# A change to a kernel

A Trainium2 kernel in raw Bass. Each change is traced through the code before it is run; then its result is given, and at the end why.

## The inputs

From the reference program:

~~~python
D_MODEL = 1024
BATCH = 1
SEQ = 256
DEPTH = 2
N_MIXERS = 4
ALPHA = (2.0 * DEPTH) ** 0.25
BETA = (8.0 * DEPTH) ** -0.25
LN_EPS = 1e-5
NEG_INF = -1e30
TINY = 1e-30
ROPE_THETA = 10000.0
MLSTM_HEADS = 8
MLSTM_QK_DIM = D_MODEL // MLSTM_HEADS // 2
MLSTM_V_DIM = D_MODEL // MLSTM_HEADS
MLSTM_CONV = 4
MLSTM_CHUNK = 64
NSA_HEADS = 16
NSA_KV_HEADS = 4
NSA_HEAD_DIM = D_MODEL // NSA_HEADS
CMP_STRIDE = 16
CMP_BLK = 2 * CMP_STRIDE
SEL_BLK = 64
N_SEL = 16
NSA_WINDOW = 512
NSA_QB = 32
FORCE_SCORE = 1e4
DIL_HEADS = 16
DIL_HEAD_DIM = D_MODEL // DIL_HEADS
DIL_GROUPS = ((128, 1), (512, 4), (2048, 16))
POOL_WINDOWS = (2, 4, 8, 16)
POOL_GROUP = D_MODEL // len(POOL_WINDOWS)
N_EXPERTS = 64
TOP_K = 8
N_EXPERT_GROUPS = 8
TOPK_GROUPS = 4
EXPERT_FF = 256
SHARED_FF = 256
ROUTED_SCALE = 2.5
ROW_BLK = 128
PLE_DIM = 256
kernel_name = "hybrid_mlstm_nsa_dilated_pool_moe"
~~~

The reference program's inputs, by name, type and shape:

~~~text
x: float32 [1, 256, 1024]
p: float32 [2, 1, 256, 256]
ln_g: float32 [2, 2, 1024]
ln_b: float32 [2, 2, 1024]
mlstm_w_in: float32 [1, 1024, 3088]
mlstm_conv: float32 [1, 4, 1024]
mlstm_ig_bias: float32 [1, 8]
mlstm_fg_bias: float32 [1, 8]
mlstm_norm_g: float32 [1, 1024]
mlstm_w_out: float32 [1, 1024, 1024]
nsa_w_in: float32 [1, 1024, 2608]
nsa_cmp_pos_k: float32 [1, 32, 64]
nsa_cmp_pos_v: float32 [1, 32, 64]
nsa_cmp_wk: float32 [1, 32, 64, 64]
nsa_cmp_wv: float32 [1, 32, 64, 64]
nsa_w_out: float32 [1, 1024, 1024]
dil_w_in: float32 [0, 1024, 7168]
dil_w_out: float32 [0, 1024, 1024]
pool_w: float32 [0, 4, 256, 256]
pool_scale: float32 [0, 1024]
router_w: float32 [2, 1024, 64]
router_bias: float32 [2, 64]
exp_w_gate: float32 [2, 64, 1024, 256]
exp_w_up: float32 [2, 64, 1024, 256]
exp_w_down: float32 [2, 64, 256, 1024]
sh_w_gate: float32 [2, 1024, 256]
sh_w_up: float32 [2, 1024, 256]
sh_w_down: float32 [2, 256, 1024]
ple_w: float32 [2, 256, 1024]
ple_gate_w: float32 [2, 1024, 1024]
~~~

## The kernel

This version passes the check below. Parts that the changes do not touch are left out, as marked.

~~~python
from contextlib import ExitStack
import numpy as np
import concourse.bass as bass
from concourse import mybir
F32 = mybir.dt.float32
BF16 = mybir.dt.bfloat16
I32 = mybir.dt.int32
ALU = mybir.AluOpType
ACT = mybir.ActivationFunctionType
AX = mybir.AxisListType
P = 128
D = 1024
T = 256
NT = T // P
KD = D // P
# ... lines 16 to 19 left out
MH, MDK, MDV, MCONV = 8, 64, 128, 4
NH, NG, NDH = 16, 4, 64
NJ = NH // NG
CSTR, CBLK = 16, 32
NCMP = T // CSTR - 1
# ... lines 25 to 27 left out
SLOT = 2048
RING = 12
EPB = 4
CAP = 64
NBLK = T // CAP
# ... lines 33 to 37 left out
    before = [("xT", g) for g in range(4)] + ["logits", "pT", "sh_gate", "sh_up", "xgL", "xgH", "rank"]
    after = [("pw", q) for q in range(4)]
    return [(layer, g) for g in before], [(layer, g) for g in after]
def mlstm_groups():
    heads = [("S", 0)]
    for h in range(MH):
        heads += ([("S", h + 1)] if h + 1 < MH else []) + [("num", h)]
    return ([("x0T", g) for g in range(4)] + ["gates", "convT"] + [("qk", g) for g in range(4)] + ["gateT"]
            + [("B", g) for g in range(4)] + [("v", g) for g in range(4)] + [("o", g) for g in range(4)]
            + heads + [("mT", g) for g in range(4)])
def nsa_groups():
    units = []
    for w in range(NPAIR + 1):
# ... lines 51 to 58 stand in the diff
LOOP_GROUPS = len(BODY_GROUPS)
N_BODIES = NE // EPB
AT, LOOP_AT = {}, []
_n = 0
for _layer, _mixer in enumerate((mlstm_groups(), nsa_groups())):
    _before, _after = tail_groups(_layer)
    for _g in [(_layer, g) for g in _mixer] + _before:
# ... lines 66 to 74 left out
PIECE_LOOP, PIECE_MIX, PIECE_OUT, PIECE_SH, PIECE_PLE = [], [], [], [], []
_n = 0
for _layer in range(DEPTH):
    PIECE_MIX.append(_n)
    _n += PIECES_MIX[_layer]
    PIECE_OUT.append(_n)
    _n += 4
    PIECE_SH.append(_n)
    _n += 3
    PIECE_LOOP.append(_n)
    _n += LOOP_PIECES * N_BODIES
# ... lines 86 to 92 stand in the diff
USED = {}
_rows = 0
ROWS_BEFORE_LOOP = []
for _layer in range(DEPTH):
    _names = ([("qk", g) for g in range(4)] + [("v", g) for g in range(4)] + [("o", g) for g in range(4)] if _layer == 0
              else ["q0", "q1", "q2", "q3", "kc", "vc", "ks", "vs", "kw", "vw"])
    for _j, _g in enumerate(_names):
        USED[PIECE_MIX[_layer] + _j] = ("bank", AT[(_layer, _g)])
    for _j in range(4):
        _rows += 1
        USED[PIECE_OUT[_layer] + _j] = ("rows", _rows)
# ... lines 104 to 106 left out
    USED[PIECE_SH[_layer] + 2] = ("rows", _rows)
    ROWS_BEFORE_LOOP.append(_rows)
    for _i in range(N_BODIES):
        for _j, (_kind, _e) in enumerate(BODY):
# ... lines 111 to 113 left out
    for _j in range(1, 4):
        _rows += 1
        USED[PIECE_PLE[_layer] + _j] = ("rows", _rows)
    USED[PIECE_PLE[_layer] + 4] = ("pg", 4 * (_layer + 1))
CONST_COLS = {}
def constants():
    parts = []
    def add(name, a):
        a = np.asarray(a, np.float32).reshape(P, -1)
        at = sum(x.shape[1] for x in parts)
# ... lines 124 to 141 left out
    half = NDH // 2
# ... lines 143 to 168 left out
        self.eng, self.sem, self.n = eng, semaphore, {}
    def step(self, ins, semaphore=None):
        s = semaphore or self.sem
        self.n[str(s)] = n = self.n.get(str(s), 0) + 1
        ins.then_inc(s, 1)
        self.eng.wait_ge(s, n)
def build(nc, a, out):
    ctx = ExitStack()
    with ctx:
        def sb(name, shape, dt=F32):
            return ctx.enter_context(nc.sbuf_tensor(name, shape, dt))
        sems = {}
        def sem(name):
            if name not in sems:
                sems[name] = ctx.enter_context(nc.semaphore(name))
            return sems[name]
        ring = sb("ring", [P, RING, SLOT])
# ... lines 186 to 190 left out
        bufC = sb("bufC", [P, 2048])
# ... lines 192 to 200 left out
        pT = sb("pT", [P, 2, T])
# ... lines 202 to 224 left out
        conv_in = sb("conv_in", [32, P])
        conv_w = sb("conv_w", [P, 32])
        gbias = sb("gbias", [MH, 2])
        gtok = sb("gtok", [P, 4, MH])
        den2 = sb("den2", [P, 2])
        hmv = sb("hmv", [P, NT, MH, 2])
        hst = sb("hst", [P, 6])
# ... lines 232 to 238 stand in the diff
        nden = sb("nden", [P, NT, NH])
        nmax = sb("nmax", [P, 2, 2, NT])
        ident_bf = sb("ident_bf", [P, P], BF16)
        later_bf = sb("later_bf", [P, P], BF16)
        acc = ctx.enter_context(nc.psum_tensor("acc", [P, NT, D], F32))
        work = [ctx.enter_context(nc.psum_tensor(f"work{b}", [P, 512], F32)) for b in range(NB_WORK)]
        def cst(name):
# ... lines 246 to 248 left out
        landed = [sem(f"landed{s}") for s in range(RING)]
# ... lines 250 to 255 left out
        more = [{n: sem(f"more_{n}{layer}") for n in ("hot", "xg", "xg_read", "gu", "silu", "hid", "turn", "turn_read", "y", "y_read", "own")} for layer in range(DEPTH)]
# ... lines 257 to 267 left out
        def loop_read(eng, layer, g, i, last_body=False):
            b, use = loop_bank(layer, g)
            eng.wait_ge(bank_free[b], i * loop_uses + (use + 1 - (loop_uses if last_body else 0)))
        def full(ins, g):
            return ins.then_inc(bank_full[AT[g] % NB_WORK], 1)
        def wait_full(eng, g):
            eng.wait_ge(bank_full[AT[g] % NB_WORK], AT[g] // NB_WORK + 1)
            return work[AT[g] % NB_WORK]
        def free(ins, g):
            return ins.then_inc(bank_free[AT[g] % NB_WORK], 1)
        def wait_free(pe, g):
            if AT[g] >= NB_WORK:
                pe.wait_ge(bank_free[AT[g] % NB_WORK], AT[g] // NB_WORK)
            return work[AT[g] % NB_WORK]
        def wait_read(eng, g):
            eng.wait_ge(bank_free[AT[g] % NB_WORK], AT[g] // NB_WORK + 1)
        qk = bufA[:].rearrange("p (c t) -> p c t", c=8)
        v_aug = bufB[:].rearrange("p (t h e) -> p t h e", t=NT, h=MH)
        sig_o = bufC[:].rearrange("p (t c) -> p t c", t=NT)
# ... lines 287 to 289 left out
        mixT = bufA[:].rearrange("p (k t) -> p k t", k=KD)
        z_flat = z[:].rearrange("p t c -> p (t c)")
        silu_flat = silu[:].rearrange("p b c -> p (b c)")
        hid_flat = hid[:].rearrange("p b c -> p (b c)")
        def decay(h):
            if h < 5:
                return z_flat[:, 384 * h:384 * (h + 1)]
            if h < 7:
                return silu_flat[:, 384 * (h - 5):384 * (h - 4)]
            return hid_flat[:, 0:384]
        pt_m = [hid_flat[:, 384:768], cw_b[:].rearrange("p e t -> p (e t)")[:, 0:384]]
        cmp_w = [z_flat.rearrange("p (l e) -> p l e", e=NDH), bufD[:].rearrange("p (l e) -> p l e", e=NDH)]
# ... lines 302 to 315 stand in the diff
        def pair_heads(w):
            half, j = w % 8 // 4, w % 4
            return [(2 * half + i) * NJ + j for i in range(2)]
        def head_rows(h):
            g = h // NJ
            return slice((g % 2) * NDH, (g % 2 + 1) * NDH), g // 2, (g // 2) * NJ + h % NJ
        x_part = [bufA[:].bitcast(BF16).rearrange("p (s t d) -> p s t d", s=2, t=NT)[:, s] for s in range(2)]
        x_part.append(bufC[:].bitcast(BF16).rearrange("p (s t d) -> p s t d", s=2, t=NT)[:, 0])
# ... lines 324 to 327 left out
        turned_e = [hid[:, pair, :] for pair in range(2)]
        block = ctx.enter_context(nc.Block())
        @block.sync
        def _(sp):
            def col(w, lo):
                return w.rearrange("(p k) n -> p k n", k=KD)[:, :, lo:lo + 256]
            def row(w, j, k=KD):
                return w.rearrange("(p k) n -> p k n", k=k)[:, 2 * j:2 * j + 2, :]
            def wait_slot(n, i=0):
                if n >= RING:
                    how, at = USED[n - RING]
                    if how == "rows":
                        sp.wait_ge(rows_used, at)
                    elif how == "pg":
                        sp.wait_ge(sem("pg_full"), at)
                    else:
                        sp.wait_ge(bank_full[at % NB_WORK], i * (LOOP_GROUPS // NB_WORK) + (at // NB_WORK + 1))
            def load(n, src):
                wait_slot(n)
                dst = ring[:, n % RING, :].rearrange("p (k n) -> p k n", k=src.shape[1])
                sp.dma_start(dst, src).then_inc(landed[n % RING], 16)
            sp.dma_start(x[:, 0], a["x"][0, 0:P]).then_inc(sem("ld_x0"), 16)
            sp.dma_start(const[:, 0:P], a["consts"][:, 0:P]).then_inc(sem("ld_ident"), 16)
            sp.dma_start(x[:, 1], a["x"][0, P:T]).then_inc(sem("ld_x1"), 16)
            for layer in range(DEPTH):
                w_in = a["mlstm_w_in" if layer == 0 else "nsa_w_in"][0]
                w_out = a["mlstm_w_out" if layer == 0 else "nsa_w_out"][0]
                n0 = PIECE_MIX[layer]
                for j in range(PIECES_MIX[layer]):
                    if layer == 1 and j < 4:
                        wait_slot(n0 + j)
                        dst = ring[:, (n0 + j) % RING, :].rearrange("p (k c g n) -> p k c g n", k=KD, c=2, g=2)
                        for c in range(2):
                            for par in range(2):
                                lo = ((2 * (j // 2) + par) * NJ + (j % 2) * 2 + c) * NDH
                                src = w_in.rearrange("(p k) n -> p k n", k=KD)[:, :, lo:lo + NDH]
                                sp.dma_start(dst[:, :, c, par, :], src).then_inc(landed[(n0 + j) % RING], 16)
# ... lines 365 to 371 stand in the diff
                n0 = PIECE_LOOP[layer]
                exp_w = {k: a[n][layer] for k, n in (("g", "exp_w_gate"), ("u", "exp_w_up"), ("d", "exp_w_down"))}
                for j, (kind, e) in enumerate(BODY):
                    wait_slot(n0 + j)
                    src = exp_w[kind][e].rearrange("(p k) n -> p (k n)", p=P)
                    sp.dma_start(ring[:, (n0 + j) % RING, :], src).then_inc(landed[(n0 + j) % RING], 16)
                with sp.Fori(0, N_BODIES - 1) as i:
                    for j, (kind, e) in enumerate(BODY):
                        wait_slot(n0 + LOOP_PIECES + j, i)
                        src = exp_w[kind][bass.ds(i * EPB + (EPB + e), 1)].rearrange("a (p k) n -> p (a k n)", p=P)
                        sp.dma_start(ring[:, (n0 + j) % RING, :], src).then_inc(landed[(n0 + j) % RING], 16)
                n0 = PIECE_PLE[layer]
                load(n0, row(a["ple_w"][layer], 0, 2))
                for j in range(4):
                    load(n0 + 1 + j, row(a["ple_gate_w"][layer], j))
# ... lines 387 to 389 left out
                sp.wait_ge(more_done[layer], 1)
                with sp.Fori(0, MORE // MORE_RUN) as run:
                    first_id = sp.value_load(more_i[0:1, bass.ds(run * MORE_RUN, 1)], min_val=0, max_val=NE * NBLK - 1)
                    with sp.If(first_id > 0):
                        with sp.Fori(0, MORE_RUN) as at:
                            m = run * MORE_RUN + at
                            block_id = sp.value_load(more_i[0:1, bass.ds(m, 1)], min_val=0, max_val=NE * NBLK - 1)
                            with sp.If(block_id > 0):
                                sp.wait_ge(more_done[layer], m + 1)
                                for j, kind in enumerate("gud"):
                                    src = exp_w[kind][bass.ds(block_id // NBLK, 1)].rearrange("a (p k) n -> p (a k n)", p=P)
                                    sp.dma_start(ring[:, (n0 + j) % RING, :], src).then_inc(more_landed[layer][j], 16)
                sp.wait_ge(sem("experts_done"), layer + 1)
            for t in range(NT):
                sp.wait_ge(sem("ple_done"), NT * (DEPTH - 1) + t + 1)
                sp.dma_start(out[0, t * P:(t + 1) * P], x[:, t]).then_inc(sem("stored"), 16)
            sp.wait_ge(sem("stored"), 16 * NT)
        @block.gpsimd
        def _(pool):
# ... lines 409 to 416 left out
            for layer in range(DEPTH):
# ... lines 418 to 421 left out
                if layer == 1:
                    wait_read(pool, (0, "gates"))
                    pool.dma_start(wgates[:], in_w[1][:, :, 2560:2608]).then_inc(sem("ld_gw"), 16)
                    for i, n in enumerate(("nsa_cmp_pos_k", "nsa_cmp_pos_v")):
                        for par in range(2):
                            pool.dma_start(pos_in[:, i, par * NDH:(par + 1) * NDH], a[n][0]).then_inc(sem("ld_pos"), 16)
                    pool.wait_ge(sem("ple_done"), NT)
                    for i, n in enumerate(("nsa_cmp_wk", "nsa_cmp_wv")):
                        for par in range(2):
                            dst = cmp_w[i][par * NDH:(par + 1) * NDH]
                            pool.dma_start(dst, a[n][0].rearrange("l d e -> d l e")).then_inc(sem("ld_cmpw"), 16)
# ... lines 433 to 449 left out
        def _(pe):
            mm = nc.tensor.matmul
# ... lines 452 to 458 left out
            def transposes(layer, name, src, ready):
                for t in range(NT):
                    pe.wait_ge(*ready[t])
                    groups = [(layer, (name, 2 * t + half)) for half in range(2)]
                    for g, last in zip(groups, turn_tile([wait_free(pe, g) for g in groups], src, t)):
                        full(last, g)
            def piece(n):
                pe.wait_ge(landed[n % RING], landed_value(n))
                return ring[:, n % RING, :]
            def proj_T(layer, name, n, interleaved=False):
                w = piece(n).rearrange("p (k c) -> p k c", k=KD)
                ps = wait_free(pe, (layer, name))
                for c in range(2):
                    cols = slice(c, None, 2) if interleaved else slice(c * P, (c + 1) * P)
# ... lines 473 to 490 left out
            def mlstm():
# ... lines 492 to 525 left out
                def scores(h):
                    rows, tile = slice((h % 2) * MDK, (h % 2 + 1) * MDK), h // 2
# ... lines 528 to 532 left out
                for h in range(MH):
# ... lines 534 to 540 left out
                    pt = pt_m[h % 2]
# ... lines 542 to 549 left out
            def nsa():
# ... lines 551 to 588 left out
                banks = [wait_free(pe, (1, f"cmp{par}")) for par in range(2)]
                for i in range(2):
                    for l in range(CBLK):
                        half, at = l // CSTR, l % CSTR
                        lo = at + half * CSTR
                        for par in range(2):
                            rows = slice(par * NDH, (par + 1) * NDH)
                            src = kp[rows, i, half, :, lo:lo + (NCMP - 1) * CSTR + 1:CSTR]
                            dst = banks[par][rows, i * 32:i * 32 + 2 * NCMP].rearrange("p (g c) -> p g c", g=2)
                            last = mm(dst, cmp_w[i][rows, l, :], src, start=(l == 0), stop=(l == CBLK - 1))
                            if i == 1 and l == CBLK - 1:
                                full(last, (1, f"cmp{par}"))
                for par in range(2):
                    wait_read(pe, (1, f"cmp{par}"))
                ps = wait_free(pe, (1, "kcrot"))
                full(mm(ps[:, 0:32], cst("rot"), kc_raw[:].rearrange("p g c -> p (g c)"), start=True, stop=True), (1, "kcrot"))
                ps = wait_free(pe, (1, "vcT"))
                for g in range(2):
                    last = nc.tensor.transpose(ps[:, g * P:(g + 1) * P], vrep_in[:, g].rearrange("p r c -> p (r c)"), ident)
# ... lines 608 to 621 stand in the diff
                    ps = wait_free(pe, (1, ("pcT", t)))
                    for g in range(NG):
                        last = nc.tensor.transpose(ps[:, g * P:(g + 1) * P], pcs[:, t, g, :], ident)
                    full(last, (1, ("pcT", t)))
# ... lines 626 to 636 stand in the diff
                    for q0, n in ((0, P), (P, T)):
                        for ps, (rows, pair, tile) in zip(banks, heads):
                            mm(ps[:, q0:q0 + n], qk[rows, tile, q0:q0 + P], kT_sw[rows, w // 8, pair, 0:n], start=True, stop=False)
                        for i, ps in enumerate(banks):
                            last = mm(ps[:, q0 + n - P:q0 + n], ident_bf[:], later_bf[:], start=False, stop=True)
                            if q0:
# ... lines 643 to 665 stand in the diff
                    if w:
                        pair_turn(w - 1)
# ... lines 668 to 676 stand in the diff
                transposes(layer, "xT", x[:], [(sem("ln_done"), NT * 2 * layer + t + 1) for t in range(NT)])
                for g in range(4):
                    wait_read(pe, (layer, ("xT", g)))
                pe.wait_ge(sem("ld_router"), 32 * (layer + 1))
                ps = wait_free(pe, (layer, "logits"))
                for t in range(NT):
                    for k in range(KD):
                        last = mm(ps[:, t * NE:(t + 1) * NE], xT[:, k, t * P:(t + 1) * P], router[:, k, :], start=(k == 0), stop=(k == KD - 1))
                full(last, (layer, "logits"))
# ... lines 686 to 691 left out
                full(last, (layer, "pT"))
# ... lines 693 to 701 left out
                mm(ps[:, 0:NE], cst("earlier"), cand[:, 0, :], start=True, stop=True)
                mm(ps[:, NE:2 * NE], cst("ones"), cand[:, 0, :], start=True, stop=False)
                mm(ps[:, NE:2 * NE], cst("earlier"), cand[:, 1, :], start=False, stop=True)
                mm(ps[:, 2 * NE:3 * NE], cst("ones"), cand[:, 0, :], start=True, stop=False)
                last = mm(ps[:, 2 * NE:3 * NE], cst("ones"), cand[:, 1, :], start=False, stop=True)
                full(last, (layer, "rank"))
                def gather(banks, n_slots):
                    per = KD // len(banks)
                    last = []
                    for k in range(KD):
                        dst = banks[k // per][:, (k % per) * n_slots:(k % per + 1) * n_slots]
# ... lines 713 to 733 left out
                def turn_weighted(ps, n_slots):
                    for t in range(NT):
                        src = weighted_1h[:, t].rearrange("p b c -> p (b c)")[:, 0:n_slots]
# ... lines 737 to 748 left out
                def scatter_half(turned, n_slots, half):
                    for t in range(NT):
                        src = turned[0:n_slots, 2 * P + t * P:2 * P + (t + 1) * P]
# ... lines 752 to 756 left out
                banks = [wait_free(pe, (layer, n)) for n in ("xgL", "xgH")]
# ... lines 758 to 760 left out
                with pe.Fori(0, N_BODIES) as i:
                    def loop_piece(kind, e):
                        n = n0 + BODY.index((kind, e))
                        pe.wait_ge(landed[n % RING], i * 16 + landed_value(n))
# ... lines 765 to 767 left out
                    def loop_gather(pair, n):
                        pe.wait_ge(sem("hot_ready"), i * 2 + (layer * (NE // 2 + 1) + n))
                        banks = [loop_wait_free(pe, layer, (g, pair), i) for g in ("xgL", "xgH")]
                        for g, last in zip(("xgL", "xgH"), gather(banks, 2 * CAP)):
                            loop_fills(last, (g, pair))
                    def loop_gate_up(pair):
                        w = [[loop_piece(k, 2 * pair + b) for k in "gu"] for b in range(2)]
                        ps = loop_wait_free(pe, layer, ("gu", pair), i)
# ... lines 776 to 778 left out
                    def loop_turn(pair):
                        pe.wait_ge(sem("weighted_ready"), i * 2 + (layer * (NE // 2 + 1) + pair + 1))
                        loop_read(pe, layer, ("gu", pair), i)
                        ps = loop_wait_free(pe, layer, ("turn", pair), i)
                        turn_hidden(ps)
                        loop_fills(turn_weighted(ps, 2 * CAP), ("turn", pair))
                    def loop_down(pair):
                        loop_read(pe, layer, ("turn", pair), i)
                        w = [loop_piece("d", 2 * pair + b) for b in range(2)]
                        banks = [loop_wait_free(pe, layer, ("y", pair, half), i) for half in range(2)]
# ... lines 789 to 843 left out
                for who in ("act", "dve"):
                    pe.wait_ge(sem("xT2_read_" + who), 2 * (layer + 1))
# ... lines 846 to 861 left out
        def _(act):
            af = nc.scalar.activation
            chain = Chain(act, sem("act_step"))
            def copies_T(layer, name, dst):
                for half in range(2):
                    ps = wait_full(act, (layer, (name, half)))
                    free(nc.scalar.copy(dst[:, 4 * half:4 * half + 4, 0:P], ps[:, :].rearrange("p (k c) -> p k c", k=4)), (layer, (name, half)))
            def mlstm():
# ... lines 870 to 875 left out
                for g in range(4):
                    wait_read(act, (0, ("qk", g)))
# ... lines 878 to 882 left out
                for g in range(4):
                    ps = wait_full(act, (0, ("v", g)))
                    src = ps[:, :].rearrange("p (t h e) -> p t h e", t=NT, h=2)
# ... lines 886 to 888 left out
                for g in range(4):
                    ps = wait_full(act, (0, ("o", g)))
                    src = ps[:, :].rearrange("p (t c) -> p t c", t=NT)
# ... lines 892 to 899 left out
            def nsa():
                copies_T(1, "x1T", xT)
                ps = wait_full(act, (1, "g"))
                free(af(gsig[:].rearrange("p t h c -> p t (h c)"), ps[:, 0:96].rearrange("p (t c) -> p t c", t=NT), ACT.Sigmoid), (1, "g"))
                for n, name in enumerate(("q0", "q1", "q2", "q3", "ks", "kw")):
# ... lines 905 to 907 left out
                    free(nc.scalar.copy(silu[:, n % 2, :], ps[:, :]), (1, name))
                    if name in ("ks", "kw"):
                        v = "vs" if name == "ks" else "vw"
                        ps = wait_full(act, (1, v))
                        free(nc.scalar.copy(v_sw[:, name == "kw"].rearrange("p t c -> p (t c)"), ps[:, :]), (1, v))
                act.wait_ge(sem("cs_ready"), 1)
                af(cs_s[:, :, :, 0:NCMP], cs_s[:, :, :, 0:NCMP], ACT.Exp, scale=NDH ** -0.5).then_inc(sem("cs_exp"), 1)
                for t in range(NT):
                    ps = wait_full(act, (1, ("pcT", t)))
                    free(nc.scalar.copy(pcT[:, t].rearrange("p g c -> p (g c)"), ps[:, :]), (1, ("pcT", t)))
                def turned(w):
                    ps = wait_full(act, (1, ("UT", w, 0)))
                    if w >= 2:
                        act.wait_ge(sem("u_pv"), 2 * (w - 2) + 1)
                    free(nc.scalar.copy(u_pT[w % 2][:, 0], ps[:, 0:384]), (1, ("UT", w, 0)))
                for w in range(NPAIR):
                    for i, h in enumerate(pair_heads(w)):
                        act.wait_ge(sem("u_max"), 2 * w + i + 1)
                        if w >= 2:
                            wait_full(act, (1, ("UT", w - 2, i)))
                        ps, p = wait_full(act, (1, ("US", w, i))), u_p[w % 2][:, i]
                        af(p[:, 0:P], ps[:, 0:P], ACT.Exp, scale=NDH ** -0.5, bias=nmax[:, w % 2, i, 0:1], accum_out=nden[:, 0, h:h + 1])
                        free(af(p[:, P:P + T], ps[:, P:P + T], ACT.Exp, scale=NDH ** -0.5, bias=nmax[:, w % 2, i, 1:2],
                                accum_out=nden[:, 1, h:h + 1]), (1, ("US", w, i)))
# ... lines 932 to 938 stand in the diff
                nc.scalar.copy(x_part[0], x[:]).then_inc(sem("x_part"), 1)
                ps = wait_full(act, (layer, "logits"))
                free(af(score[:].rearrange("p t e -> p (t e)"), ps[:, 0:NT * NE], ACT.Sigmoid), (layer, "logits"))
                for s in range(1, 3):
                    act.wait_ge(sem("x_rest"), 2 * layer + s)
                    nc.scalar.copy(x_part[s], x_rest).then_inc(sem("x_part"), 1)
                ps = wait_full(act, (layer, "sh_gate"))
                free(af(silu[:, 1, :], ps[:, :], ACT.Silu), (layer, "sh_gate"))
                ps = wait_full(act, (layer, "xgL"))
                free(nc.scalar.copy(xg[:, 0:4, :].rearrange("p k c -> p (k c)"), ps[:, :]), (layer, "xgL"))
                with act.Fori(0, N_BODIES) as i:
                    def read(ins, g):
                        ins.then_inc(bank_free[loop_bank(layer, g)[0]], 1)
                    def copied(g, dst):
                        ps = loop_full(act, layer, g, i)
                        read(nc.scalar.copy(dst, ps[:, :]), g)
                    def gate(pair):
                        ps = loop_full(act, layer, ("gu", pair), i)
# ... lines 957 to 968 left out
                with act.Fori(0, MORE // MORE_RUN) as run:
                    first_id = act.value_load(more_i[0:1, bass.ds(run * MORE_RUN, 1)], min_val=0, max_val=NE * NBLK - 1)
                    with act.If(first_id > 0):
                        with act.Fori(0, MORE_RUN) as at:
                            m = run * MORE_RUN + at
                            block_id = act.value_load(more_i[0:1, bass.ds(m, 1)], min_val=0, max_val=NE * NBLK - 1)
                            with act.If(block_id > 0):
                                act.wait_ge(s["xg"], m + 1)
                                nc.scalar.copy(xg[:, :, 0:CAP], work[0][:, :].rearrange("p (k c) -> p k c", k=KD)).then_inc(s["xg_read"], 1)
# ... lines 978 to 980 left out
                for half in range(2):
                    act.wait_ge(sem("xT2_full"), 4 * layer + half + 1)
                    src = acc[:, 0, half * 512:(half + 1) * 512].rearrange("p (k c) -> p k c", k=4)
                    nc.scalar.copy(xT[:, 4 * half:4 * half + 4, 0:P], src).then_inc(sem("xT2_read_act"), 1)
                for q in range(4):
                    act.wait_ge(sem("pg_full"), 4 * layer + q + 1)
                    c = slice((q % 2) * 512, (q % 2 + 1) * 512)
                    af(sig_o[:, q // 2, c], acc[:, q // 2, c], ACT.Sigmoid).then_inc(sem("sig_ready"), 1)
# ... lines 989 to 995 left out
        def _(dve):
            chain = Chain(dve, sem("dve_step"))
            step = chain.step
            copy, ts, tt, stt = nc.vector.tensor_copy, nc.vector.tensor_scalar, nc.vector.tensor_tensor, nc.vector.scalar_tensor_tensor
            def copies_T(layer, name, dst):
                for half in range(2):
                    g = (layer, (name, 2 + half))
                    ps = wait_full(dve, g)
                    free(copy(dst[:, 4 * half:4 * half + 4, P:T], ps[:, :].rearrange("p (k c) -> p k c", k=4)), g)
            def mlstm():
# ... lines 1006 to 1014 left out
                stt(gbuf[:, 2, :], gbuf[:, 1, :], -1.0, gbuf[:, 1, :], ALU.mult, ALU.max).then_inc(sem("gabs"), 1)
# ... lines 1016 to 1021 left out
                ts(gbuf[:, 5, :], gbuf[:, 5, :], -1.0, None, ALU.mult).then_inc(sem("gneg"), 1)
# ... lines 1023 to 1025 left out
                for g in range(4):
                    ps = wait_full(dve, (0, ("qk", g)))
                    for c in range(2):
                        ch = 2 * g + c
                        y, src = qk[:, ch, :], ps[:, c * T:(c + 1) * T]
# ... lines 1031 to 1069 left out
                ts(hmv[:, :, :, 1], hmv[:, :, :, 1], EPS, None, ALU.add).then_inc(sem("hvar"), 1)
# ... lines 1071 to 1082 left out
                for t in range(NT):
                    tt(hm_flat[:, t, :], hm_flat[:, t, :], sig_o[:, t, :], ALU.mult).then_inc(sem("mix_ready"), 1)
                copies_T(0, "mT", mixT)
            iota_pair = cst("iota").unsqueeze(1).unsqueeze(1).to_broadcast([P, NT, 2, CAP])
            def norm(n):
# ... lines 1088 to 1092 left out
                for t in range(NT):
                    step(stt(z[:, t, :], x[:, t, :], ALPHA, acc[:, t, :], ALU.mult, ALU.add), sem("acc_read") if t == NT - 1 else None)
# ... lines 1095 to 1098 left out
                    ts(lnmv[:, t, 1:2], lnmv[:, t, 1:2], EPS, None, ALU.add).then_inc(sem("ln_var"), 1)
                dve.wait_ge(sem("ld_ln"), 32 * n)
                for t in range(NT):
# ... lines 1102 to 1104 left out
                    step(stt(x[:, t, :], z[:, t, :], lnmv[:, t, 1:2], ln_p[:, 1, :], ALU.mult, ALU.add), sem("ln_done"))
# ... lines 1106 to 1165 left out
            def make_weighted(first):
                weight = cw[:, :, bass.ds(first, 2)].unsqueeze(3).to_broadcast([P, NT, 2, CAP])
                tt(weighted_1h[:], onehot[:], weight, ALU.mult).then_inc(sem("weighted_ready"), 1)
            def nsa():
# ... lines 1170 to 1177 left out
                def rope(n, name, dst):
                    ps = wait_full(dve, (1, name))
                    raw = silu[:, n % 2, :].rearrange("p (c t) -> p c t", c=2)
                    tmp = hid[:, n % 2, :].rearrange("p (c t) -> p c t", c=2)
# ... lines 1182 to 1186 left out
                def with_positions(i, name):
                    ps = wait_full(dve, (1, name))
                    for half in range(2):
                        for g in range(2):
                            src = ps[:, g * T:(g + 1) * T].rearrange("p (c l) -> p c l", l=CSTR)
                            pos = posT[:, i, half * CSTR:(half + 1) * CSTR].unsqueeze(1).to_broadcast([P, T // CSTR, CSTR])
                            last = tt(kp[:, i, half, g, :].rearrange("p (c l) -> p c l", l=CSTR), src, pos, ALU.add)
                    free(last, (1, name))
                rope(0, "rq0", qk[:, 0:2, :])
                rope(1, "rq1", qk[:, 2:4, :])
                rope(2, "rq2", qk[:, 4:6, :])
                with_positions(0, "kc")
                rope(3, "rq3", qk[:, 6:8, :])
# ... lines 1200 to 1202 left out
                step(nc.vector.memset(kc_raw[:], 0.0))
                step(nc.vector.memset(vrep_in[:], 0.0))
                step(nc.vector.memset(silu[:], 0.0))
                for par in range(2):
                    rows = slice(par * NDH, (par + 1) * NDH)
                    ps = wait_full(dve, (1, f"cmp{par}"))
                    copy(kc_raw[rows, :, 0:NCMP], ps[rows, 0:2 * NCMP].rearrange("p (g c) -> p g c", g=2))
                    for g in range(2):
                        v = ps[rows, 32 + g * NCMP:32 + (g + 1) * NCMP].unsqueeze(1).to_broadcast([NDH, 4, NCMP])
                        last = copy(vrep_in[rows, g, :, 0:NCMP], v)
                    free(last, (1, f"cmp{par}"))
                    wait_read(dve, (1, f"cmp{par}"))
                ps = wait_full(dve, (1, "kcrot"))
                cc = cst("cos_c").unsqueeze(1).to_broadcast([P, 2, 16])
# ... lines 1217 to 1243 stand in the diff
                step(last, sem("cs_ready"))
                dve.wait_ge(sem("cs_exp"), 1)
                for t in range(NT):
                    mk = mmul[:, t, 0:NCMP].unsqueeze(1).to_broadcast([P, NH, NCMP])
                    last = tt(cs_s[:, t, :, 0:NCMP], cs_s[:, t, :, 0:NCMP], mk, ALU.mult)
                step(last)
# ... lines 1250 to 1284 stand in the diff
                        dve.wait_ge(sem("u_pv"), 2 * (w - 2) + 2)
                    free(copy(u_pT[w % 2][:, 1], ps[:, 0:384]), (1, ("UT", w, 1)))
                for w in range(NPAIR):
                    for i in range(2):
                        ps = wait_full(dve, (1, ("US", w, i)))
                        m = nmax[:, w % 2, i]
                        if w >= 2:
                            wait_read(dve, (1, ("US", w - 2, i)))
                        nc.vector.reduce_max(m[:, 0:1], ps[:, 0:P], axis=AX.X, negate=True)
                        step(nc.vector.reduce_max(m[:, 1:2], ps[:, P:P + T], axis=AX.X, negate=True))
# ... lines 1295 to 1305 stand in the diff
                free(copy(pT[:].rearrange("p k t -> p (k t)"), ps[:, :]), (layer, "pT"))
                choose(layer)
                ps = wait_full(dve, (layer, "sh_up"))
                wait_read(dve, (layer, "sh_gate"))
                free(tt(hid[:, 1, :], silu[:, 1, :], ps[:, :], ALU.mult), (layer, "sh_up"))
                assign_slots(layer)
                hot0 = layer * (NE // 2 + 1)
# ... lines 1313 to 1315 left out
                free(copy(xg[:, 4:8, :].rearrange("p k c -> p (k c)"), ps[:, :]), (layer, "xgH"))
                with dve.Fori(0, N_BODIES) as i:
                    def read(ins, g):
                        ins.then_inc(bank_free[loop_bank(layer, g)[0]], 1)
                    def hidden(pair):
                        ps = loop_full(dve, layer, ("gu", pair), i)
                        dve.wait_ge(sem("silu_ready"), i * 2 + (layer * (NE // 2) + pair + 1))
                        read(tt(hid_e, sil_e, ps[:, FF:2 * FF], ALU.mult), ("gu", pair))
                    def copied(g, dst):
                        ps = loop_full(dve, layer, g, i)
                        read(copy(dst, ps[:, :]), g)
# ... lines 1327 to 1345 left out
                with dve.Fori(0, MORE // MORE_RUN) as run:
                    first_id = dve.value_load(more_i[0:1, bass.ds(run * MORE_RUN, 1)], min_val=0, max_val=NE * NBLK - 1)
                    with dve.If(first_id > 0):
                        with dve.Fori(0, MORE_RUN) as at:
                            m = run * MORE_RUN + at
                            block_id = dve.value_load(more_i[0:1, bass.ds(m, 1)], min_val=0, max_val=NE * NBLK - 1)
                            with dve.If(block_id > 0):
# ... lines 1353 to 1358 left out
                                tt(onehot[:, :, 0, :], iota, shifted[:].unsqueeze(2).to_broadcast([P, NT, CAP]), ALU.is_equal).then_inc(s["own"], 1)
                                dve.wait_ge(s["own"], m * 2 + 2)
                                weight = cw[:, :, bass.ds(e, 1)].to_broadcast([P, NT, CAP])
                                tt(weighted_1h[:, :, 0, :], onehot[:, :, 0, :], weight, ALU.mult).then_inc(s["hot"], 1)
                                dve.wait_ge(s["gu"], m + 1)
                                dve.wait_ge(s["silu"], m + 1)
                                tt(hid_e[0:CAP], sil_e[0:CAP], work[1][0:CAP, FF:2 * FF], ALU.mult).then_inc(s["hid"], 1)
# ... lines 1366 to 1368 left out
                                copy(turned_e[0][0:CAP, 2 * P:4 * P], work[2][0:CAP, 2 * P:4 * P]).then_inc(s["turn_read"], 1)
                                dve.wait_ge(s["y"], m + 1)
                                copy(y_sb[0:CAP, 0:512], work[3][0:CAP, :])
                                copy(y_sb[0:CAP, 512:1024], work[0][0:CAP, :]).then_inc(s["y_read"], 1)
                norm(2 * layer + 2)
                for half in range(2):
                    dve.wait_ge(sem("xT2_full"), 4 * layer + 2 + half + 1)
                    src = acc[:, 1, half * 512:(half + 1) * 512].rearrange("p (k c) -> p k c", k=4)
                    copy(xT[:, 4 * half:4 * half + 4, P:T], src).then_inc(sem("xT2_read_dve"), 1)
# ... lines 1378 to 1411 left out
~~~

## The check

Each version is built for the chip and then run in the instruction-level simulator with its race detector on. The run must end, and the outputs must be finite and agree with the reference within bounds. A version can fail by a data race, a semaphore race, a deadlock, NaN or inf, wrong values, a read of memory that it has not written, or a refusal by the build. The simulator fills memory that was never written with NaN and refuses most reads of bytes that still belong to an earlier tile. The race detector takes semaphore waits and drains, with what follows from them, as order. Queue order serves between TensorE's matmuls and transposes, except in the row-tile case below; on another engine it does not order a compute instruction's write after an earlier compute instruction's read, whatever the distance. It also counts as data races, when nothing orders them, two engines on one PSUM bank and 32-partition quadrant, reads included; two matmuls from different row tiles of one tiling mode into one bank and quadrant; and two Pool instructions in which different Q7 cores both read or both write the same 16 partitions, the cores being counted from each operand's start partition. A wait on an engine's compute instruction covers its earlier compute instructions. Most reads of SBUF or PSUM bytes last written under another tensor's name are refused, padding included.

## Change 1, to the kernel above

~~~diff
--- before.py
+++ after.py
@@ -51,8 +51,7 @@
         units += ([("US", w, 0), ("US", w, 1)] if w < NPAIR else []) + ([("UT", w - 1, 0), ("UT", w - 1, 1)] if w else [])
     return ([("x1T", g) for g in range(4)] + ["g", "pos"]
             + ["q0", "q1", "rq0", "q2", "rq1", "q3", "rq2", "kc", "rq3", "vc", "ks", "vs", "rks", "kw", "vw", "rkw"]
-            + ["cmp0", "cmp1", "kcrot", "vcT"] + [("cs", t, par) for t in range(NT) for par in range(2)]
-            + [("pcT", 0), ("pcT", 1)] + units + [("nT", g) for g in range(4)])
+            + ["cmp0", "cmp1", "kcrot", "vcT", ("cs", 0), ("cs", 1), ("pcT", 0), ("pcT", 1)] + units)
 NPAIR = NH
 BODY_GROUPS = [("gu", 0), ("xgL", 1), ("xgH", 1), ("turn", 0), ("gu", 1), ("y", 0, 0), ("y", 0, 1),
                ("turn", 1), ("y", 1, 0), ("xgL", 0), ("xgH", 0), ("y", 1, 1)]
@@ -86,7 +85,7 @@
     PIECE_PLE.append(_n)
     _n += 5
 def landed_value(n):
-    extra = sum(3 for m in range(PIECE_MIX[1], PIECE_MIX[1] + 4) if m <= n and m % RING == n % RING)
+    extra = sum(3 for first in (PIECE_MIX[1], PIECE_OUT[1]) for m in range(first, first + 4) if m <= n and m % RING == n % RING)
     return 16 * (n // RING + 1 + extra)
 MORE_PIECE = [n + 5 for n in PIECE_PLE]
 BODY = [(k, e) for pair in range(2) for e in (2 * pair, 2 * pair + 1) for k in "gu"] + [("d", e) for e in range(EPB)]
@@ -232,7 +231,8 @@
         pos_in = sb("pos_in", [CBLK, 2, P])
         posT = sb("posT", [P, 2, CBLK])
         kc_raw = sb("kc_raw", [P, 2, 16])
-        kcT = sb("kcT", [P, 2, 16])
+        kc_rot = sb("kc_rot", [P, 2, 16])
+        kcT = sb("kcT", [P, 2, 2, 16])
         kc_t = sb("kc_t", [P, 2, 16])
         gsig = sb("gsig", [P, NT, NH, 3])
         cst16 = sb("cst16", [P, NT, NH])
@@ -302,14 +302,12 @@
         kp = bufC[:].rearrange("p (v half g t) -> p v half g t", v=2, half=2, g=2)
         kT_sw = bufB[:, 0:1024].rearrange("p (s g t) -> p s g t", s=2, g=2)
         v_sw = bufB[:, 1024:2048].rearrange("p (s t c) -> p s t c", s=2, t=NT)
-        o_flat = bufC[:].rearrange("p (t c) -> p t c", t=NT)
-        o_v = bufC[:].rearrange("p (t h e) -> p t h e", t=NT, h=NH)
-        acc_h = acc[:].rearrange("p t (h e) -> p t h e", h=NH)
+        acc_pair = acc[:].rearrange("p t (w q) -> p (t w) q", q=T)
         cs_s = hid_flat[:, 0:512].rearrange("p (t h c) -> p t h c", t=NT, h=NH)
         cs_p = silu_flat.rearrange("p (t h c) -> p t h c", t=NT, h=NH)
         vrep_in = cw_b[:].rearrange("p e t -> p (e t)")[:, 0:256].rearrange("p (g r c) -> p g r c", g=2, r=4)
         vrep = cw_b[:].rearrange("p e t -> p (e t)")[:, 256:512]
-        v_blk = z_flat[:, 1024:2048].rearrange("p (g j e) -> p g j e", g=NG, j=NJ)
+        v_cmp = z_flat[:, 1024:1024 + NG * NDH]
         pcT = bufD[:, 1024:2048].rearrange("p (t g c) -> p t g c", t=NT, g=NG)
         u_p = [v[:, 0:768].rearrange("p (i c) -> p i c", i=2) for v in (silu_flat, z_flat)]
         u_pT = [bufD[:, lo:lo + 768].rearrange("p (i c) -> p i c", i=2) for lo in (0, 1024)]
@@ -365,7 +363,15 @@
                     else:
                         load(n0 + j, col(w_in, 256 * j))
                 for j in range(4):
-                    load(PIECE_OUT[layer] + j, row(w_out, j))
+                    if layer == 0:
+                        load(PIECE_OUT[0] + j, row(w_out, j))
+                        continue
+                    n = PIECE_OUT[1] + j
+                    wait_slot(n)
+                    for c in range(2):
+                        for i, h in enumerate(pair_heads(2 * j + c)):
+                            dst = ring[i * NDH:(i + 1) * NDH, n % RING, c * D:(c + 1) * D]
+                            sp.dma_start(dst, w_out[h * NDH:(h + 1) * NDH, :]).then_inc(landed[n % RING], 16)
                 load(PIECE_SH[layer], col(a["sh_w_gate"][layer], 0))
                 load(PIECE_SH[layer] + 1, col(a["sh_w_up"][layer], 0))
                 load(PIECE_SH[layer] + 2, row(a["sh_w_down"][layer], 0, 2))
@@ -608,14 +614,10 @@
                 full(last, (1, "vcT"))
                 pe.wait_ge(sem("kc_ready"), 1)
                 for t in range(NT):
-                    banks = [wait_free(pe, (1, ("cs", t, par))) for par in range(2)]
-                    for i in range(NH // 2):
-                        for par in range(2):
-                            h = (2 * (i // NJ) + par) * NJ + i % NJ
-                            rows, pair, tile = head_rows(h)
-                            last = mm(banks[par][:, i * 16:i * 16 + NCMP], qk[rows, tile, t * P:(t + 1) * P], kcT[rows, pair, 0:NCMP], start=True, stop=True)
-                            if i == NH // 2 - 1:
-                                full(last, (1, ("cs", t, par)))
+                    ps = wait_free(pe, (1, ("cs", t)))
+                    for w in range(NH // 2):
+                        last = mm(ps[:, w * 32:(w + 1) * 32], qk[:, w, t * P:(t + 1) * P], kcT[:, w // 4].rearrange("p i c -> p (i c)"), start=True, stop=True)
+                    full(last, (1, ("cs", t)))
                 pe.wait_ge(sem("pc_ready"), 1)
                 pcs = silu_flat.rearrange("p (t g c) -> p t g c", t=NT, g=NG)
                 for t in range(NT):
@@ -626,11 +628,12 @@
                 wait_read(pe, (1, "vcT"))
                 for t in range(NT):
                     wait_read(pe, (1, ("pcT", t)))
-                for half in range(2):
-                    for g in range(2 * half, 2 * half + 2):
-                        for t in range(NT):
-                            last = mm(acc[:, t, g * 256:(g + 1) * 256], pcT[:, t, g, :], v_blk[:, g].rearrange("p j e -> p (j e)"), start=True, stop=True)
-                    last.then_inc(sem("pv_half"), 1)
+                def to_output(w, i, q, stationary, moving, first=False):
+                    return mm(acc_pair[i * NDH:(i + 1) * NDH, w % 8, q], stationary, moving, start=(first and w % 2 == 0), stop=True, skip_group_check=True)
+                for w in range(8):
+                    for i, h in enumerate(pair_heads(w)):
+                        g, rows = h // NJ, slice(32 * (h % NJ), 32 * (h % NJ + 1))
+                        to_output(w, i, slice(0, T), v_cmp[rows, g * NDH:(g + 1) * NDH], pcT[rows, :, g, :], first=True)
                 def pair_scores(w):
                     heads = [head_rows(h) for h in pair_heads(w)]
                     banks = [wait_free(pe, (1, ("US", w, i))) for i in range(2)]
@@ -643,23 +646,19 @@
                                 full(last, (1, ("US", w, i)))
                 def pair_turn(w):
                     for i in range(2):
-                        wait_read(pe, (1, ("US", w, i)))
+                        pe.wait_ge(sem("u_scaled"), 2 * w + i + 1)
                         ps = wait_free(pe, (1, ("UT", w, i)))
                         for c in range(3):
                             last = nc.tensor.transpose(ps[:, c * P:(c + 1) * P], u_p[w % 2][:, i, c * P:(c + 1) * P], ident)
                         full(last, (1, ("UT", w, i)))
                 def pair_values(w):
-                    br = w // 8
-                    if w % 4 == 0:
-                        pe.wait_ge(sem("o_half"), 2 * br + w % 8 // 4 + 1)
-                    for i, h in enumerate(pair_heads(w)):
-                        g = h // NJ
+                    for i in range(2):
                         wait_read(pe, (1, ("UT", w, i)))
-                        pt, vv = u_pT[w % 2][:, i], v_sw[:, br, :, g * NDH:(g + 1) * NDH]
-                        mm(acc_h[:, 0, h, :], pt[:, 0:P], vv[:, 0, :], start=True, stop=True)
-                        mm(acc_h[:, 1, h, :], pt[:, P:T], vv[:, 0, :], start=True, stop=False)
-                        last = mm(acc_h[:, 1, h, :], pt[:, T:T + P], vv[:, 1, :], start=False, stop=True)
-                        last.then_inc(sem("u_pv"), 1)
+                    parts = [(u_pT[w % 2][:, i], v_sw[:, w // 8, :, h // NJ * NDH:(h // NJ + 1) * NDH]) for i, h in enumerate(pair_heads(w))]
+                    for i, (pt, vv) in enumerate(parts):
+                        to_output(w, i, slice(0, T), vv[:, 0, :], pt[:, 0:T])
+                    for i, (pt, vv) in enumerate(parts):
+                        to_output(w, i, slice(P, T), vv[:, 1, :], pt[:, T:T + P]).then_inc(sem("u_pv"), 1)
                 for w in range(NPAIR + 1):
                     if w < NPAIR:
                         pair_scores(w)
@@ -668,9 +667,8 @@
                         if w > 1:
                             pair_values(w - 2)
                 pair_values(NPAIR - 1)
-                transposes(1, "nT", o_flat, [(sem("o_done"), t + 1) for t in range(NT)])
-                for g in range(4):
-                    wait_read(pe, (1, ("nT", g)))
+                for who in ("act", "dve"):
+                    pe.wait_ge(sem("oT_read_" + who), 2)
                 for j in range(4):
                     rows_to_acc(mixT, PIECE_OUT[1] + j, j, j == 0, j == 3)
             def tail(layer):
@@ -932,7 +930,9 @@
                     if w:
                         turned(w - 1)
                 turned(NPAIR - 1)
-                copies_T(1, "nT", mixT)
+                for half in range(2):
+                    act.wait_ge(sem("u_pv"), 2 * (8 + 4 * half + 2))
+                    nc.scalar.copy(mixT[:, 4 * half:4 * half + 2], acc_pair[:, 4 * half:4 * half + 2]).then_inc(sem("oT_read_act"), 1)
             def tail(layer):
                 copies_T(layer, "xT", xT)
                 act.wait_ge(sem("ln_done"), NT * (2 * layer + 1))
@@ -1217,27 +1217,26 @@
                 sc = cst("sin_c").unsqueeze(1).to_broadcast([P, 2, 16])
                 free(tt(kc_t[:], ps[:, 0:32].rearrange("p (g c) -> p g c", g=2), sc, ALU.mult), (1, "kcrot"))
                 wait_read(dve, (1, "kcrot"))
-                step(tt(kcT[:], kc_raw[:], cc, ALU.mult))
-                tt(kcT[:], kcT[:], kc_t[:], ALU.add).then_inc(sem("kc_ready"), 1)
-                step(nc.vector.memset(v_blk[:], 0.0))
+                tt(kc_rot[:], kc_raw[:], cc, ALU.mult)
+                step(nc.vector.memset(kcT[:], 0.0))
+                for i in range(2):
+                    rows = slice(i * NDH, (i + 1) * NDH)
+                    last = tt(kcT[rows, :, i, :], kc_rot[rows], kc_t[rows], ALU.add)
+                last.then_inc(sem("kc_ready"), 1)
                 ps = wait_full(dve, (1, "vcT"))
-                for g in range(NG):
-                    for j in range(NJ):
-                        rows = slice(32 * j, 32 * (j + 1))
-                        last = copy(v_blk[rows, g, j, :], ps[rows, g * NDH:(g + 1) * NDH])
-                free(last, (1, "vcT"))
+                free(copy(v_cmp, ps[:, 0:NG * NDH]), (1, "vcT"))
                 madd = cst("cmask_add").rearrange("p (t c) -> p t c", t=NT)
                 mmul = cst("cmask_mul").rearrange("p (t c) -> p t c", t=NT)
                 for t in range(NT):
-                    for par in range(2):
-                        ps = wait_full(dve, (1, ("cs", t, par)))
-                        for pair in range(2):
-                            h = (2 * pair + par) * NJ
-                            src = ps[:, pair * 64:(pair + 1) * 64].rearrange("p (j c) -> p j c", j=NJ)[:, :, 0:NCMP]
+                    ps = wait_full(dve, (1, ("cs", t)))
+                    src = ps[:, 0:256].rearrange("p (half j i c) -> p half i j c", half=2, j=NJ, i=2)
+                    for half in range(2):
+                        for i in range(2):
+                            h = (2 * half + i) * NJ
                             mk = madd[:, t, 0:NCMP].unsqueeze(1).to_broadcast([P, NJ, NCMP])
-                            last = tt(cs_s[:, t, h:h + NJ, 0:NCMP], src, mk, ALU.add)
-                        free(last, (1, ("cs", t, par)))
-                        wait_read(dve, (1, ("cs", t, par)))
+                            last = tt(cs_s[:, t, h:h + NJ, 0:NCMP], src[:, half, i, :, 0:NCMP], mk, ALU.add)
+                    free(last, (1, ("cs", t)))
+                    wait_read(dve, (1, ("cs", t)))
                 step(nc.vector.reduce_max(cst16[:], cs_s[:, :, :, 0:NCMP], axis=AX.X))
                 for t in range(NT):
                     last = tt(cs_s[:, t, :, 0:NCMP], cs_s[:, t, :, 0:NCMP], cst16[:, t, :].unsqueeze(2).to_broadcast([P, NH, NCMP]), ALU.subtract)
@@ -1250,35 +1249,10 @@
                 step(nc.vector.reduce_sum(cst16[:], cs_s[:, :, :, 0:NCMP], axis=AX.X))
                 step(ts(cst16[:], cst16[:], 1e-30, None, ALU.max))
                 step(nc.vector.reciprocal(cst16[:], cst16[:]))
+                step(tt(cst16[:], cst16[:], gsig[:, :, :, 0], ALU.mult))
                 for t in range(NT):
                     last = tt(cs_p[:, t, :, 0:NCMP], cs_s[:, t, :, 0:NCMP], cst16[:, t, :].unsqueeze(2).to_broadcast([P, NH, NCMP]), ALU.mult)
                 last.then_inc(sem("pc_ready"), 1)
-                def gather_half(br, half, tile_done=None):
-                    hs = slice(8 * half, 8 * half + 8)
-                    if br == 0:
-                        dve.wait_ge(sem("pv_half"), half + 1)
-                    else:
-                        dve.wait_ge(sem("u_pv"), NH * (br - 1) + 8 * (half + 1))
-                    for t in range(NT):
-                        if br == 0:
-                            s = gsig[:, t, hs, 0]
-                        else:
-                            step(nc.vector.reciprocal(nden[:, t, hs], nden[:, t, hs]))
-                            step(tt(cst16[:, t, hs], nden[:, t, hs], gsig[:, t, hs, br], ALU.mult))
-                            s = cst16[:, t, hs]
-                        s = s.unsqueeze(2).to_broadcast([P, 8, NDH])
-                        if br == 0:
-                            last = tt(o_v[:, t, hs, :], acc_h[:, t, hs, :], s, ALU.mult)
-                        else:
-                            tmp = hid_flat[:, 0:512].rearrange("p (h e) -> p h e", h=8)
-                            step(tt(tmp, acc_h[:, t, hs, :], s, ALU.mult))
-                            last = tt(o_v[:, t, hs, :], o_v[:, t, hs, :], tmp, ALU.add)
-                        step(last, tile_done or (sem("o_half") if t == NT - 1 else None))
-                gather_half(0, 0)
-                gather_half(0, 1)
-                dve.wait_ge(sem("pv_half"), 2)
-                for t in range(NT):
-                    wait_full(dve, (1, ("pcT", t)))
                 def turned(w):
                     ps = wait_full(dve, (1, ("UT", w, 1)))
                     if w >= 2:
@@ -1295,11 +1269,17 @@
                         ts(m, m, NDH ** -0.5, None, ALU.mult).then_inc(sem("u_max"), 1)
                     if w:
                         turned(w - 1)
-                    if w >= 5 and (w - 5) % 4 == 0:
-                        gather_half(1 + (w - 5) // 8, (w - 5) // 4 % 2)
+                    for i, h in enumerate(pair_heads(w)):
+                        wait_read(dve, (1, ("US", w, i)))
+                        p = u_p[w % 2][:, i]
+                        step(nc.vector.reciprocal(nden[:, :, h], nden[:, :, h]))
+                        for t, cols in enumerate((slice(0, P), slice(P, P + T))):
+                            last = ts(p[:, cols], p[:, cols], nden[:, t, h:h + 1], gsig[:, t, h, w // 8 + 1:w // 8 + 2], ALU.mult, ALU.mult)
+                        last.then_inc(sem("u_scaled"), 1)
                 turned(NPAIR - 1)
-                gather_half(2, 1, sem("o_done"))
-                copies_T(1, "nT", mixT)
+                for half in range(2):
+                    dve.wait_ge(sem("u_pv"), 2 * (8 + 4 * half + 4))
+                    copy(mixT[:, 4 * half + 2:4 * half + 4], acc_pair[:, 4 * half + 2:4 * half + 4]).then_inc(sem("oT_read_dve"), 1)
             def tail(layer):
                 copies_T(layer, "xT", xT)
                 ps = wait_full(dve, (layer, "pT"))
~~~

### Trace

**Step 1. Inventory.**
- Group list: ("cs", t, par) becomes ("cs", t), and the "nT" groups go. Layer 1 has six fewer work groups.
- `landed_value`: 3 extra increments for the four pieces from `PIECE_OUT[1]`.
- Buffers: new `kc_rot` [P,2,16]; `kcT` grows to [P,2,2,16].
- Views: `o_flat`, `o_v` and `acc_h` go. `acc_pair` is `acc` as [P, 8, 256]; `v_cmp` is z_flat columns 1024 to 1279 and replaces `v_blk`.
- sync: layer 1 w_out loads as four 64-row DMAs per piece, `landed` += 64.
- TensorE: "cs" with K=128; compressed values by `to_output` into `acc_pair`; `pair_turn` waits on `u_scaled`; `pair_values` accumulates in `acc_pair`; `oT_read_*` replaces the nT transposes.
- ScalarE and VectorE: `mixT` copied out of `acc_pair`; `u_p` scaled in place; `gather_half` goes, with its `pv_half`, `o_half` and pcT waits.

**Step 2. Piece loading.** Piece j, c = 0, 1 and i = 0, 1 give four DMAs of 16, so 64 in total. The value asked for is 16·(n//RING+1) plus 16·3 once for that piece. Any later piece in the slot keeps the 3, because m <= n holds. Partitions i·64 to i·64+63 and columns c·1024 to c·1024+1023 fill all 2048 columns, and `wait_slot(n)` stands before them. The count closes.

**Step 3. kcT and the cs scores.** `kc_rot` is written, then the memset of `kcT` is stepped. The wait on the memset covers the earlier `kc_rot` write. `kc_t` is covered by `wait_read(dve, (1, "kcrot"))`. Two adds fill rows 0–63 at i=0 and rows 64–127 at i=1, and `last.then_inc(sem("kc_ready"), 1)` releases TensorE. The other row half stays zero, so a K=128 matmul of tile w gives head i in its own 16 columns: 32 columns × 8 = 256, inside one bank. VectorE reads (half j i c) with h=(2·half+i)·NJ+j, which is `pair_heads`. The `wait_full` on ("cs", t) precedes that read. This closes.

**Step 4. vcT to v_cmp.** Does v_cmp have the right rows? vrep_in is [P,2,4,32], so its transposed rows are 32r+c and its columns are g·128+par·64+e, hence 64·(KV group)+e. The memset of `vrep_in` makes row 32r+15 and above within each 32 zero. `free(copy(v_cmp, ...), (1, "vcT"))` pairs with TensorE's `wait_read(pe, (1, "vcT"))`. The `pcT` rows are 32j+c of group g, and TensorE waits for both pcT reads. Data and order of the operands close.

**Step 5. The compressed matmuls, by hand.** The lines are `rows = slice(32 * (h % NJ), 32 * (h % NJ + 1))` and `mm(acc_pair[i * NDH:(i + 1) * NDH, w % 8, q], ...)`. The output is [64, 256] fp32, one KiB per partition, so pairs w = 2b and 2b+1 share PSUM bank b of `acc`.
- w=0, i=0: h=0, rows 0–31, output partitions 0–63, bank 0, first half, start=True.
- w=0, i=1: h=4, rows 0–31, partitions 64–127, bank 0.
- w=1, i=0: h=1, rows 32–63, partitions 0–63, bank 0, second half, start=False.
- w=1, i=1: h=5, rows 32–63, partitions 64–127, bank 0.
- w=2: rows 64–95, bank 1; w=3: rows 96–127, bank 1.
- w=6: rows 64–95 and w=7: rows 96–127, both bank 3.

The accumulate flags are sound: w=0 clears the bank's bits in its quadrants, and w=1 overwrites where they are clear.

**Step 6. Are the row tiles ordered?** K=32 starting at partition 0 against 32 makes two row tiles of one mode, since both have 32 rows and 64 columns. They write bank 0, quadrants 0 and 1, for i=0, and quadrants 2 and 3 for i=1. The Trainium skill's page on PSUM says different row tiles cannot access one PSUM bank at the same time and that software must synchronise them; two such writes into one bank × quadrant raise the collision. The page on TensorE says matmuls on different row groups run concurrently, starting about 4 ns apart. Between w=0, i=0 and w=1, i=0 stands only w=0, i=1: no `wait_ge`, no drain. Start and end order within the queue does not separate the writes, and the check gives queue order no force across row tiles. Disjoint columns do not help, because the rule goes by bank and quadrant. Nothing closes this. The same clash occurs in banks 1, 2 and 3.

**Step 7. Did the removed code have it?** The removed matmul took `pcT[:, t, g, :]` and `v_blk[:, g]` over all 128 rows, with the block structure in zeros, so there was one full-height row tile. The removed cs matmuls with 64-row operands used a bank per `par`. The new 32-row form has neither protection.

**Step 8. Window and selection values.** `vv` and `pt` have K=128, so no row tile differs there. Columns 0–255 take key tile 0 and columns 128–255 add key tile 1; this matches the score columns 0:P and P:P+T. `u_pv` rises by 2 per pair, after every matmul of part one, so `2*(w-2)+1` covers i=0 and `+2` covers i=1.

**Step 9. Scaling in place.** VectorE waits on ("US", w, i) read, which covers both Exp writes and `nden`. The reciprocal is stepped, then two `ts` work on disjoint columns with two fp32 [P,1] scalars. `u_scaled` = 2w+i+1 gates the transposes. Reuse of `nden` by w+8 is behind `u_max`, incremented later on VectorE than that scaling. Reuse of `u_p` waits on UT(w-2). `u_pT[1]` overlaps `pcT` in bufD, but its writers wait for UT(1), issued after the compressed matmuls and filled by a later TensorE instruction, so this is ordered.

**Step 10. Final copies.** ScalarE waits 2·(8+2)=20, all of pair 9, and reads pairs 0 and 1, which is bank 0; VectorE waits 24 and reads bank 1. Half 1: 28 for bank 2, 32 for bank 3. TensorE's next writes lie in later banks. `mixT` tiles 0–1 overlay `qk` tiles 0–1, whose last readers are the scores of pairs 8 and 9, done before 20. Each engine raises its `oT_read` twice and TensorE waits for 2. No cycle appears: TensorE turns w−1 after scaling w−1, and VectorE reaches turned(w−1) after that scaling.

**Step 11. Weighing.** One fault stands: neighbouring pairs of the compressed branch write one bank and quadrant from different row tiles with nothing between. It is in straight-line code and holds on every schedule. The group renumbering behind left-out lines cannot be judged, but nothing printed there fails. The forecast is a data race reported at the w=0 and w=1 compressed matmuls into `acc`.

Verdict before the run: it fails with a data race (chance of passing: 6 in 100).

### Result

The version failed with a data race.

~~~text
PsumBankConflict: PSUM bank conflict (core 0): PE WRITE(acc) and the earlier PE WRITE(acc) both use PSUM bank 0, partitions 0-31, and nothing orders them: the earlier instruction is PE instruction #4014 and engine PE is only synchronized with PE instructions through #4013. PSUM collision: two Tensor Engine matmuls from different row tiles (stationary operands at SBUF partitions 0 and 32, tiling mode 32x64) write the same PSUM bank quadrant (partitions 0-63 and 0-63) without ordering. The PE array runs different row tiles of one tiling mode concurrently; on trn2 this is NRT error 1004 (PSUM_COLLISION) at 4 or more fp32 columns per matmul and silently wrong sums at 1-2 columns.
Prior Instruction I-2012 :  PE Matmult wait:S[bank_free3]>=70 out=[dt.float32@acc_set:[[2048, 64], [1, 256]]] in=[dt.float32@bufD_set+1024:[[2048, 32], [512, 2], [1, 128]], dt.float32@z_set+1024:[[2048, 32], [1, 64]]] start_tensor_calc=True stop_tensor_calc=True tile_size=(32, 64) tile_position=(0, 0) 
Current Instruction I-2014 :  PE Matmult out=[dt.float32@acc_set+256:[[2048, 64], [1, 256]]] in=[dt.float32@bufD_set+66560:[[2048, 32], [512, 2], [1, 128]], dt.float32@z_set+66560:[[2048, 32], [1, 64]]] start_tensor_calc=False stop_tensor_calc=True tile_size=(32, 64) tile_position=(32, 0) 
~~~

## Trying a fix

Step 6 already found this: the prior I-2012, tile_position (0, 0), is w=0, i=0, and I-2014, at (32, 0), is w=1, i=0, both on bank 0 with mode 32x64. This repair supplies a completion wait between the row tiles, in banks 1 to 3 too.

~~~diff
--- before.py
+++ after.py
@@ -631,8 +631,13 @@
                 def to_output(w, i, q, stationary, moving, first=False):
                     return mm(acc_pair[i * NDH:(i + 1) * NDH, w % 8, q], stationary, moving, start=(first and w % 2 == 0), stop=True, skip_group_check=True)
-                for w in range(8):
-                    for i, h in enumerate(pair_heads(w)):
-                        g, rows = h // NJ, slice(32 * (h % NJ), 32 * (h % NJ + 1))
-                        to_output(w, i, slice(0, T), v_cmp[rows, g * NDH:(g + 1) * NDH], pcT[rows, :, g, :], first=True)
+                for odd in range(2):
+                    if odd:
+                        pe.wait_ge(sem("pv_even"), 8)
+                    for w in range(odd, 8, 2):
+                        for i, h in enumerate(pair_heads(w)):
+                            g, rows = h // NJ, slice(32 * (h % NJ), 32 * (h % NJ + 1))
+                            last = to_output(w, i, slice(0, T), v_cmp[rows, g * NDH:(g + 1) * NDH], pcT[rows, :, g, :], first=True)
+                            if not odd:
+                                last.then_inc(sem("pv_even"), 1)
                 def pair_scores(w):
                     heads = [head_rows(h) for h in pair_heads(w)]
~~~

Even pairs write banks 0 to 3 once each, then odd pairs do. Four even pairs of two matmuls give eight increments, so the wait for 8 orders every odd write behind every even one and cannot block. The start flags still clear each bank before its odd half. Later accumulation waits on UT reads, which follow these matmuls. One semaphore is added. The remaining risk is a second fault in renumbered banks or left-out lines; passing is likely. Chance of passing: 83 in 100.

The patched version passed the check.

The run confirms, in the simulator only as no chip ran it, that the wait removes the conflict. It cures the fault: each odd pair's writes start after all eight even ones finish. Only pairs sharing a bank needed that, so the possible overlap of an odd pair with an even pair in another bank is given up. The 32-row operands, the shared banks and the rest of the change stay.

## Why change 1 failed

The deciding rule is in the Trainium skill's PSUM page: different row tiles of one tiling mode may not write one bank and quadrant without synchronisation, whatever columns they use. Before the change, the zero blocks of `v_blk` let each compressed matmul span all 128 rows, so there was one row tile and queue order served.

A chip would be harmed: the page measures error 1004 from 4 fp32 columns per matmul, and these have 256.

The trace in hindsight. The forecast was right. Step 6 decided it, on the pair w=0 and w=1 at i=0 found in step 5. The recount agrees: 64 increments per output piece, 256 score columns, `u_pv` values 20, 24, 28 and 32, six fewer groups. Step 2 leaves out one term: with the ten layer 1 names listed for `USED`, output pieces 2 and 3 lie in the slots of `PIECE_MIX[1]` and the piece after it, so their value holds 16·3 twice; `landed_value` adds both, and the count still closes. The passing run supports, for the simulator, the orders argued in steps 3 and 8 to 10, and the left-out group numbering that step 11 could not judge, since the patched version keeps those lines. The same clash in banks 1, 2 and 3 follows from the code; the failing run stopped at bank 0, and the patch's one wait covers all four.

To carry over. When a change slices matmul operands to 32 or 64 partitions, list each matmul's start partition beside its output bank and quadrant. Writes from two row tiles of one tiling mode into one bank and quadrant need an order beyond that of the queue, such as a semaphore wait, or separate banks or quadrants, even with disjoint columns.
